# A change to a kernel

A Trainium2 kernel in raw Bass. Each change is traced through the code before it is run; then its result is given, and at the end why.

## The inputs

From the reference program:

~~~python
D_MODEL = 1024
BATCH = 1
SEQ = 512
DEPTH = 1
N_MIXERS = 2
N_ATTN_LAYERS = (DEPTH + N_MIXERS - 1) // N_MIXERS
N_FOURIER_LAYERS = DEPTH // N_MIXERS
N_DIFF_HEADS = 8
DIFF_HEAD_DIM = D_MODEL // N_DIFF_HEADS // 2
DIFF_V_DIM = 2 * DIFF_HEAD_DIM
Q_BLOCK = 128
N_FOURIER_GROUPS = 4
FOURIER_GROUP_DIM = D_MODEL // N_FOURIER_GROUPS
N_EXPERT_GROUPS = 4
EXPERTS_PER_GROUP = 4
N_EXPERTS = N_EXPERT_GROUPS * EXPERTS_PER_GROUP
EXPERT_TOP_K = 2
D_EXPERT = D_MODEL // 2
N_ADA = 6
ADA_INIT_SCALE = 0.5
EPS = 1e-6
DEPTH_2 = 2
N_ATTN_HEADS = 8
HEAD_DIM = D_MODEL // 16
ATTN_DIM = N_ATTN_HEADS * HEAD_DIM
FORGET_BIAS_MEAN = 3.0
POOL_WINDOWS = (2, 4, 8, 16)
N_POOL_GROUPS = len(POOL_WINDOWS)
POOL_GROUP_DIM = D_MODEL // 8
POOL_DIM = N_POOL_GROUPS * POOL_GROUP_DIM
EVEN_IN_DIM = 3 * ATTN_DIM + N_ATTN_HEADS + POOL_DIM
EVEN_MIX_DIM = ATTN_DIM + POOL_DIM
CONV_DIM = D_MODEL
CONV_WIDTH = 31
D_FF = 2816
FFN_CONV_WIDTH = 3
N_EVEN = (DEPTH_2 + 1) // 2
def setup_inputs(seed=0):
    out = dict(first_inputs(seed))
    for name, value in second_inputs(seed + 1).items():
        if name != "x":
            out[name + "_2"] = value
    return out
def setup_inputs(seed=0):
    import zlib
    import numpy as np
    out = dict(_drawn_inputs(seed))
    spreads = {}
    factors = {'norm_mix': 5.969,
     'norm_ffn': 4.306,
     'attn_lam_q1': 200.0,
     'attn_lam_k1': 53.16,
     'attn_lam_q2': 8.0,
     'attn_lam_k2': 8.0,
     'attn_subln': 6.316,
     'router_group_b': 8.0,
     'router_expert_b': 8.0,
     'even_q_norm_g_2': 6.118,
     'even_k_norm_g_2': 4.964,
     'odd_dw_b_2': 3.254,
     'odd_ln_b_2': 6.627,
     'ffn_conv_b_2': 3.172}
    for name, (base, spread) in spreads.items():
        noise = np.random.default_rng([zlib.crc32(name.encode()), seed]).standard_normal(out[name].shape)
        drawn = base * np.exp(spread * noise) if base else spread * noise
        out[name] = __import__('jax').numpy.asarray(drawn.astype(out[name].dtype))
    for name, factor in factors.items():
        out[name] = (out[name] * factor).astype(out[name].dtype)
    return out
~~~

## The kernel

This version passes the check below. Parts that the changes do not touch are left out, as marked.

~~~python
from contextlib import ExitStack
import concourse.bass as bass
from concourse import mybir
F32 = mybir.dt.float32
F32R = mybir.dt.float32r
I32 = mybir.dt.int32
U32 = mybir.dt.uint32
ALU = mybir.AluOpType
ACT = mybir.ActivationFunctionType
AX = mybir.AxisListType
P = 128
T = 512
NT = T // P
D = 1024
KC = D // P
H = 8
DH = 64
NE = 16
NG = 4
# ... lines 20 to 22 left out
FC = FF // P
WIN = (2, 4, 8, 16)
TAPS = 31
SLOTS = 4
AHEAD = 2
RING = 12
# ... lines 29 to 32 left out
MEAN = 6
SUMMED = KC - 2
LATE = 2
COPIES = 2 * NE - LATE
# ... lines 37 to 42 left out
A_GROUPS = 32 // SLOTS
STREAM_B = 180
POOL_TAPS = 9
SHIFTS = 4
GROUPS = P // 32
PE_SETS = 3
# ... lines 49 to 54 stand in the diff
ON_FRESH = (3, 5, 7, 9)
CONV_I = 24
LAM_INIT = 0.2
Q2, K2, U2, OUT2 = 4, 5, 6, 16
GSTEPS = NT * H
SPREAD_AFTER = {15: 4, 16: 5, 18: 6, 19: 7}
# ... lines 61 to 73 left out
CONST = Cols([("eps", 1), ("eps2", 1), ("one", 1), ("pick", NT * P), ("ident", P), ("upto", P), ("before", P), ("dist", 2 * T - P), ("causal", P),
# ... lines 75 to 81 left out
class Stream:
    def __init__(self, sem, name, src, raw, hi, lo, loaded=None, before=0):
        self.src, self.raw, self.hi, self.lo = src, raw, hi, lo
        self.loaded = [sem(f"{name}_loaded{s}") for s in range(SLOTS)] if loaded is None else loaded
        self.before = before
        self.hi_done = sem(f"{name}_hi_done")
        self.lo_done = sem(f"{name}_lo_done")
        self.used = sem(f"{name}_used")
    def load(self, sp, i, c, src_i=None):
        s = c % SLOTS
        j = i if src_i is None else src_i
        src = self.src[j:j + 1, s] if isinstance(j, int) else self.src[bass.ds(j, 1), s]
        sp.wait_ge(self.lo_done, i * SLOTS + (c + 1))
        sp.dma_start(self.raw[:, s, :], src).then_inc(self.loaded[s], 16)
    def split_hi(self, act, i, c):
        s = c % SLOTS
        act.wait_ge(self.loaded[s], i * 16 + (self.before + 16 * (c // SLOTS + 1)))
        act.wait_ge(self.used, i * SLOTS + (c + 1))
        act.activation(self.hi[:, s, :], self.raw[:, s, :], ACT.Copy).then_inc(self.hi_done, 1)
    def split_lo(self, dve, i, c):
        s = c % SLOTS
        dve.wait_ge(self.hi_done, i * SLOTS + (c + 1))
        dve.tensor_tensor(self.lo[:, s, :], self.raw[:, s, :], self.hi[:, s, :].bitcast(F32),
                          ALU.subtract).then_inc(self.lo_done, 1)
    def ready(self, pe, i, c):
# ... lines 107 to 112 left out
class ExpertStream:
    def __init__(self, sem, src, ring, hi, lo, loaded):
        self.src, self.ring, self.hi, self.lo = src, ring, hi, lo
        self.loaded = loaded
        self.hi_done = sem("m_hi_done")
        self.lo_done = sem("m_lo_done")
        self.used = sem("m_used")
    def load(self, sp, base, i, c):
        sp.wait_ge(self.lo_done, base + (c + 1))
        src = self.src[i:i + 1, c] if isinstance(i, int) else self.src[bass.ds(i, 1), c]
        sp.dma_start(self.ring[:, c], src).then_inc(self.loaded[c][0], 16)
    def split_hi(self, act, base, lap, c):
        loaded, before = self.loaded[c % RING]
        act.wait_ge(loaded, lap * 16 + (before + 16 * (c // RING + 1)))
        act.wait_ge(self.used, base + (c + 1))
        act.activation(self.hi[c % PARTS_M], self.ring[:, c % RING], ACT.Copy).then_inc(self.hi_done, 1)
    def split_lo(self, dve, base, c):
        dve.wait_ge(self.hi_done, base + (c + 1))
        dve.tensor_tensor(self.lo[c % PARTS_M], self.ring[:, c % RING], self.hi[c % PARTS_M].bitcast(F32),
                          ALU.subtract).then_inc(self.lo_done, 1)
    def ready(self, pe, base, c):
# ... lines 134 to 138 left out
def build(nc, a, out):
    ctx = ExitStack()
    with ctx:
        def sb(name, shape, dt=F32, stack=ctx):
            return stack.enter_context(nc.sbuf_tensor(name, shape, dt))
        def sem(name):
# ... lines 145 to 155 left out
        with ExitStack() as st:
            tmp = sb("tmp", [P, 4, T], stack=st)
# ... lines 158 to 172 left out
        std, rstd = junk[:, 0], junk[:, 1]
# ... lines 174 to 205 left out
        with ExitStack() as st:
# ... lines 207 to 220 left out
            r_kept = const[:, CONST["before"].start:CONST["before"].start + T]
            sel = const[:, CONST["before"].start:CONST["dist"].stop].rearrange("p (h c) -> p h c", h=H)
# ... lines 223 to 229 left out
        with ExitStack() as st:
            with ExitStack() as st2:
                act_out = sb("act_out", [P, KC, T], stack=st2)
            blocks = act_out[:].rearrange("p k (n c) -> p (k n) c", c=32)
            c_lo = sb("c_lo", [P, KC, T], F32R, stack=st)
            c_hi = sb("c_hi", [P, KC, T], F32R, stack=st)
            conv = sb("conv", [P, KC, T], stack=st)
# ... lines 237 to 242 stand in the diff
        with ExitStack() as st:
            with ExitStack() as st2:
                sb("h_tok_at", [P, KC * T], stack=st2)
                h_tok = sb("h_tok", [P, NT, D], stack=st2)
            y_tok = sb("y_tok", [P, 2, NT, D], stack=st)
            e_x0 = sb("e_x0", [P, D], stack=st)
# ... lines 249 to 256 left out
            e_y0 = sb("e_y0", [P, D], stack=st)
            m_hi = sb("m_hi", [P, PARTS_M - SLOTS, 1024], F32R, stack=st)
            m_lo = sb("m_lo", [P, PARTS_M - SLOTS, 1024], F32R, stack=st)
            e_x = [e_x0, sb("e_x1", [P, D], stack=st)]
            e_y = [e_y0, sb("e_y1", [P, D], stack=st)]
# ... lines 262 to 277 left out
            std_of = tmp[:, 0].rearrange("p (t c) -> p t c", t=NT)
# ... lines 279 to 285 left out
        h_dram = nc.dram_tensor("h_dram", (T, D), F32, kind="Internal").ap()
        s_dram = nc.dram_tensor("s_dram", (1, D), F32, kind="Internal").ap()
        y_dram = nc.dram_tensor("y_dram", (2 * T + LATE, D), F32, kind="Internal").ap()
        c_dram = nc.dram_tensor("c_dram", (H, T), F32, kind="Internal").ap()
        ps = ctx.enter_context(nc.psum_tensor("ps", [P, 8, T], F32))
        SSQ, RB = 7, 6
        def o_bank(h):
            return SSQ if h < 5 or h == H - 1 else h - 5
        def s_bank(g):
            return 0 if g >= CARRY else g % 2 * 2
        def p_bank(m):
# ... lines 297 to 302 stand in the diff
            return g // 8, g % 2, g % 8 // 2
        def turned_at(t):
            return (0, 2, 4, 0)[t]
        R_AT = 2 * P
        LAM_AT = T - 2
        STEPS = NT * H
# ... lines 309 to 312 left out
        def C(name, i=0, w=None):
            s = CONST[name]
            return const[:, s] if w is None else const[:, s.start + i:s.start + i + w]
        def PR(name, i=0, w=None):
            s = PARAM[name]
            return param[:, s] if w is None else param[:, s.start + i:s.start + i + w]
# ... lines 319 to 322 left out
        sa = Stream(sem, "a", a["w_a"], raw, w_hi, w_lo)
        def sems(names):
            return [sem(n) for n in names.split()]
        in_const, in_x, in_x1, in_param, in_c = sems("in_const in_x in_x1 in_param in_c")
        in_ada = [sem(f"in_ada{f}") for f in range(KC)]
        in_late = [sem(f"in_late{s}") for s in range(SLOTS)]
        sb_ = Stream(sem, "b", a["w_b"], raw, w_hi, w_lo, in_late, 16 * KC)
        fetched = [sem(f"fetched{s}") for s in range(2)]
        sm = ExpertStream(sem, a["w_m"], ring, [w_hi[:, s] for s in range(SLOTS)] + [m_hi[:, s] for s in range(PARTS_M - SLOTS)],
# ... lines 332 to 336 left out
        late_done = sem("late_done")
        x_new, sq_done, sq_free = sems("x_new sq_done sq_free")
        std_done, rstd_done, rms_step, rb_done = sems("std_done rstd_done rms_step rb_done")
        t_done, hhi_done, hlo_done = sems("t_done hhi_done hlo_done")
# ... lines 341 to 357 left out
        out_sem = sem("out_sem")
# ... lines 359 to 361 left out
        wf_done = sem("wf_done")
        f_step, f_exp = sems("f_step f_exp")
        negc_done, glu_zero = ones_done, rb_copied
        sel_done = sem("sel_done")
        c_stored, c_spread = in_c, y_loaded
        win_step, mix_step, mixed_done, pool_mm = sems("win_step mix_step mixed_done pool_mm")
        g_ck, g_nck, g_s, g_free, g_nm, g_exp, g_r, g_p = sems(
            "g_ck g_nck g_s g_free g_nm g_exp g_r g_p")
        g_tr, g_pt, g_o, g_hi, g_lo = sems("g_tr g_pt g_o g_hi g_lo")
        tap0, tap1, conv_done, silu2, gv_done, ghi_done, glo_done, down_done = sems(
            "tap0 tap1 conv_done silu2 gv_done ghi_done glo_done down_done")
# ... lines 373 to 378 stand in the diff
        def shifted_rows(p, g, first, sets):
            n = SHIFTS * (sets - 1) + T
            rows = glu[32 * g:32 * (g + 1), p, first:first + n]
            return shifted[:, p, g, 0:n], bass.AP(rows.tensor, rows.offset, [rows.ap[0], [1, SHIFTS], rows.ap[1]])
        block = ctx.enter_context(nc.Block())
        @block.sync
        def _(sp):
# ... lines 386 to 419 left out
            sp.dma_start(shift_read[:], s_dram.broadcast_to([P, D])).then_inc(shift_in, 16)
# ... lines 421 to 469 left out
            def shift_rows_of(q, p, first, sets, groups=GROUPS):
                sp.wait_ge(glu_done, q + 3)
                for g in range(groups):
                    sp.dma_start(*shifted_rows(p, g, first, sets)).then_inc(shifted_in[p], 16)
# ... lines 474 to 493 left out
        def _(act):
            norm = [0]
            def rms_square(n, j, k, ready=None, src=x, sem=x_new):
                if j == 0:
                    sqrt_table()
                if ready is not None:
                    act.wait_ge(sem, ready + j + 1)
                act.wait_ge(sq_free, KC * n + j + 1)
                act.activation(tmp[:, j % 4], src[:, k], ACT.Square).then_inc(sq_done, 1)
            def squares_of_both(ready):
                for j, k in enumerate(LAST_FIRST):
                    act.wait_ge(x_new, ready + j + 1)
                    act.wait_ge(sq_free, KC * 2 + max(4, 2 * j - 2))
                    act.activation(tmp[:, j % 4], x[:, k], ACT.Square).then_inc(sq_done, 1)
            def sqrt_table():
                act.activation(scrap[:, 0:1], ones[:, 0:1], ACT.Sqrt)
            def rms_squares(n, ready=None, src=x, order=range(KC), sem=x_new):
                for j, k in enumerate(order):
                    rms_square(n, j, k, ready, src, sem)
            def gained_hi(k, f, ready):
                act.wait_ge(x_new, ready + k + 1)
                act.activation(h_hi[:, k], x[:, k], ACT.Copy, scale=PR("ffn_norm", f * KC + k, 1)).then_inc(hhi_done, 1)
# ... lines 516 to 525 left out
            def rms_std(n):
                act.wait_ge(sq_free, 4 + KC * (n + 1))
                act.activation(std, ps[:, sum_bank(n), 0:P], ACT.Sqrt, bias=C("eps"), scale=1.0 / D).then_inc(std_done, 1)
# ... lines 529 to 579 left out
            def exps(g, half):
                act.wait_ge(nm_ready, g + 1)
                act.activation(at_p[:, g % 2 * 2 + half], at_p[:, g % 2 * 2 + half], ACT.Exp,
                               bias=at_nm[:, g % 2, half:half + 1],
# ... lines 584 to 734 left out
            def square_qk(i, key):
                bank = 5 if key else 3 if i else SSQ
# ... lines 737 to 739 left out
                act.activation(sq2[:, key], ps[:, bank], ACT.Square).then_inc(b_sq, 1)
            def ln_qk(i, key):
                act.wait_ge(b_ms, 2 * i + key + 1)
                bank = SSQ if i else 2 + key
                act.activation(sq2[:, key], ps[:, bank], ACT.Ln, bias=C("eps")).then_inc(b_ln, 1)
# ... lines 745 to 747 left out
            def evict_u(i):
                sb_.multiplied(act, 0, U2 + 3 * i)
                act.activation(u2[:, i, 16:], ps[:, 1], ACT.Copy).then_inc(u2_done, 1)
            def pooled_hi(g):
                act.wait_ge(pool_mm, g + 1)
                act.activation(a_hi[:, NG + g], ps[:, SSQ], ACT.Copy, scale=PR("pool_scale", g, 1)).then_inc(hhi_done, 1)
            def first_neg_c():
                act.wait_ge(g_ck, 1)
                act.activation(nck[:, 0], ps[:, 0], ACT.Copy).then_inc(g_nck, 1)
            def g_exps(g):
                n = (head_step(g)[2] + 1) * P
                act.wait_ge(g_nm, g + 1)
                act.activation(tmp[:, g % 4, 0:n], tmp[:, g % 4, 0:n], ACT.Exp, bias=at_nm[:, g % 2, 0:1],
                               accum_out=at_sum[:, g % 2, 0:1]).then_inc(g_exp, 1)
            def g_turned(g):
                n = head_step(g)[2] + 1
                act.wait_ge(g_tr, g + 1)
                if g >= 2:
                    act.wait_ge(g_o, g // 2)
                act.activation(pt2[:, g % 2, 0:n].rearrange("p k c -> p (k c)"), ps[:, 4, 0:n * P], ACT.Copy)\
                   .then_inc(g_pt, 1)
            def g_out_hi(both):
                i, q = both // NT, both % NT
                act.wait_ge(g_o, both + 1)
                act.activation(a_hi[:, i, q * P:(q + 1) * P], ps[:, RB, 0:P], ACT.Copy).then_inc(g_hi, 1)
# ... lines 773 to 824 left out
            def ffn_act(f, n, t_at, i0, c0):
                rms_std(n)
                sb_.split_hi(act, i0, c0 + AHEAD)
                def up(it, first):
                    for c in range(SLOTS):
# ... lines 830 to 834 left out
                        act.activation(tmp[:, c], ps[:, c], ACT.Identity,
                                       scale=PR_at("ffn_w", it, 6, 3 * p + (f * 2 + val) * 3 * FC + 2),
                                       bias=PR_at("ffn_b", it, 2, p + (f * 2 + val) * FC)).then_inc(tap0, 1)
                        if val:
                            act.wait_ge(conv_done, it * 4 + (f * 2 * FC + 4 + c))
                            act.activation(tmp[:, c - 1], tmp[:, c - 1], ACT.Silu).then_inc(silu2, 1)
                            act.wait_ge(gv_done, it * 2 + (f * FC + p + 1))
                            at = slice(p, p + 1) if first else bass.ds(it * 2 + p, 1)
                            act.activation(gv_hi[:, at], tmp[:, c:c + 1], ACT.Copy).then_inc(ghi_done, 1)
# ... lines 844 to 858 left out
            def conv_act(it, first, last=False):
                for c in range(SLOTS):
                    if first and c == 1:
                        sb_.split_hi(act, 22, 2 + c + AHEAD)
                    if c % 2:
# ... lines 864 to 866 left out
                        act.activation(sig[:, p], ps[:, c], ACT.Sigmoid).then_inc(sig_done, 1)
# ... lines 868 to 873 left out
                        act.activation(part[:, p], glu[:, p, 0:T], ACT.Identity, bias=PR_at("dw_b", it, 2, p),
                                       scale=PR_at("dw_w", it, 2 * TAPS, p * TAPS)).then_inc(prod_done, 1)
                        for j in range(1, POOL_TAPS):
                            if j in SPLIT_AT:
                                sb_.split_hi(act, it + 22, 2 + c + 3 + SPLIT_AT.index(j))
                            n = p * (POOL_TAPS - 1) + j - 1
                            act.wait_ge(part_step, it * (2 * POOL_TAPS - 2) + (n + 1))
                            act.activation(prod[:, n % 4], glu[:, p, j:j + T], ACT.Copy,
                                           scale=PR_at("dw_w", it, 2 * TAPS, p * TAPS + j)).then_inc(prod_done, 1)
            conv_act(0, True)
# ... lines 884 to 891 stand in the diff
                act.activation(act_out[:, k], tmp[:, k % 4], ACT.Silu, bias=PR("ln_b", k, 1)).then_inc(ln_silu, 1)
                act.wait_ge(ln_silu, k + 1)
                act.activation(c_hi[:, k], act_out[:, k], ACT.Copy).then_inc(hhi_done, 1)
            split_and_square(sb_, 26, 2, KC, 8, 5 * KC, 1, gain=1)
            ffn_act(1, 8, 6 * KC, 28, 2)
        @block.tensor
        def _(pe):
            def rms_sum(n, k, src=None):
                pe.wait_ge(sq_done, KC * n + k + 1)
                sum_of(tmp[:, k % 4] if src is None else src[:, k], 0, k == 0, k == KC - 1, bank=sum_bank(n))
            def sum_of(sq, at, first, end, by=None, bank=SSQ, free=True):
                for t in range(NT):
                    last = pe.matmul(ps[32 * t:32 * (t + 1), bank, at:at + P], ones[:, 0:32] if by is None else by, sq[:, t * P:(t + 1) * P],
                                     start=first, stop=end, skip_group_check=True, tile_position=(0, 32 * t))
                if free:
                    last.then_inc(sq_free, 1)
            def rms_three(n, j):
                if j == SUMMED - 1:
                    pe.wait_ge(sq_free, 4 + KC * n + SUMMED)
                    sum_of(squares_of(n), 0, True, False, bank=sum_bank(n), free=False)
# ... lines 912 to 932 stand in the diff
            def parts_made(k, at):
                pe.wait_ge(hlo_done, at + k + 1)
            def product(dst, w, k, first, last, src_hi=None, src_lo=None):
                hi, lo = w
                a_hi = h_hi[:, k] if src_hi is None else src_hi
                a_lo = h_lo[:, k] if src_lo is None else src_lo
                pe.matmul(dst, hi, a_hi, start=first, stop=False, skip_group_check=True)
                pe.matmul(dst, hi, a_lo, start=False, stop=False, skip_group_check=True)
                return pe.matmul(dst, lo, a_hi, start=False, stop=last, skip_group_check=True)
            def two_products(i, c, banks, at=None, stream=sb_, between=None, src=None):
                stream.ready(pe, i, c + 1)
                for k in range(KC):
# ... lines 945 to 948 left out
                    for n in range(2):
                        last = product(ps[:, banks + n], stream.parts(c + n, k), k, k == 0, k == KC - 1,
                                       *(() if src is None else (src[0][:, k], src[1][:, k])))
# ... lines 952 to 959 left out
            pe.sem_inc(sa.used, SLOTS)
            pe.sem_inc(sq_free, 4)
# ... lines 962 to 964 left out
            pe.wait_ge(rstd_done, 1)
# ... lines 966 to 1013 left out
            def turn_o(h):
                if h == 0:
                    pe.wait_ge(acc_free, 2 * H)
                elif h < 5 or h == H - 1:
                    pe.wait_ge(hlo_done, KC + min(h, 5))
# ... lines 1019 to 1298 left out
            def mean_square(i, key):
# ... lines 1300 to 1306 left out
                bank = SSQ if i else 2 + key
# ... lines 1308 to 1314 left out
            def running_sum():
                pe.wait_ge(f_step, 4)
                first = True
                for t in range(NT):
                    for j in range(t + 1):
                        last = pe.matmul(ps[:, RB, (NT + t) * H:(NT + t + 1) * H], C("upto") if j == t else ones[:],
                                         fl[:, 4, j * H:(j + 1) * H], start=first, stop=(j == t), skip_group_check=True)
                        first = False
# ... lines 1323 to 1373 left out
            def out_part(m, k, last_k=False):
                if m not in began:
# ... lines 1376 to 1378 left out
                    elif m == 3:
                        pe.wait_ge(hlo_done, 3 * KC + NG)
# ... lines 1381 to 1386 left out
                else:
                    pe.wait_ge(hlo_done, 3 * KC + k - NG + 1)
# ... lines 1389 to 1448 left out
            def ffn_pe(f, n, h_at, i0, c0):
                def statistics(k):
# ... lines 1451 to 1453 left out
                    if k == KC - 1:
                        pe.wait_ge(rstd_done, n + 1)
# ... lines 1456 to 1501 left out
            def taps(it, p, last=False):
# ... lines 1503 to 1506 left out
                pe.wait_ge(sq_done, q + (MEAN * KC - 1))
                pe.wait_ge(blocks_done, 1 + (2 if last else 1))
                for n in range(sets):
                    for g in range(GROUPS):
                        done = pe.matmul(ps[32 * g:32 * (g + 1), 4 + p], blocks[:, at + (g * sets + n)],
                                         shifted[:, p, g, SHIFTS * n:SHIFTS * n + T], start=(n == 0), stop=(n == sets - 1),
                                         skip_group_check=True, tile_position=(0, 32 * g))
                done.then_inc(pe_taps, 1)
            def chunk_pair(it, first):
                if first:
                    two_products(22, 2, 0, lambda k: 4 * KC + NG)
                for c in range(2 if first else 0, SLOTS):
                    sb_.ready(pe, it + 22, 2 + c)
# ... lines 1520 to 1523 left out
                    if c == 1:
                        taps(it - 1, 1)
                    if c == 3:
                        taps(it, 0, it == KC // 2 - 1)
            pe.sem_inc(pe_taps, 2)
# ... lines 1529 to 1552 stand in the diff
                                             op0=ALU.mult, op1=ALU.mult).then_inc(t_done, 1)
                def lo(k):
                    dve.wait_ge(hhi_done, h_at + k + 1)
                    if bias is None:
                        ins = dve.tensor_tensor(h_lo[:, k], tmp[:, k % 4], h_hi[:, k].bitcast(F32), ALU.subtract)
                    else:
                        ins = dve.scalar_tensor_tensor(out=h_lo[:, k], in0=tmp[:, k % 4], scalar=bias(k),
                                                       in1=h_hi[:, k].bitcast(F32), op0=ALU.add, op1=ALU.subtract)
                    ins.then_inc(hlo_done, 1)
# ... lines 1562 to 1570 left out
            dve.sem_inc(sa.lo_done, SLOTS)
# ... lines 1572 to 1575 left out
            dve.tensor_scalar(subln[:], PR("subln"), 1.0 - LAM_INIT, None, ALU.mult).then_inc(lam_step, 1)
# ... lines 1577 to 1584 left out
            for k in range(KC):
# ... lines 1586 to 1589 left out
                dve.scalar_tensor_tensor(out=scale1[:, k:k + 1], in0=mod[:, KC + k:KC + k + 1], scalar=1.0,
                                         in1=PR("norm_mix", k, 1), op0=ALU.add, op1=ALU.mult).then_inc(mod_done, 1)
                if k == 0:
                    dve.wait_ge(rb_done, 1)
                    dve.tensor_copy(rb_kept[:], ps[:, RB]).then_inc(rb_copied, 1)
# ... lines 1595 to 1597 left out
                dve.scalar_tensor_tensor(out=tmp[:, k % 4], in0=x[:, k], scalar=scale1[:, k:k + 1], in1=rb_kept[:],
                                         op0=ALU.mult, op1=ALU.mult).then_inc(t_done, 1)
                sa.split_lo(dve, 0, k)
                dve.wait_ge(hhi_done, k + 1)
                dve.scalar_tensor_tensor(out=h_lo[:, k], in0=tmp[:, k % 4], scalar=mod[:, k:k + 1],
                                         in1=h_hi[:, k].bitcast(F32), op0=ALU.add, op1=ALU.subtract).then_inc(hlo_done, 1)
# ... lines 1604 to 1609 left out
            dve.tensor_tensor(neg_lam[:, 0:1], lam_exp[:, 1:2], lam_exp[:, 0:1], ALU.subtract).then_inc(lam_step, 1)
            dve.wait_ge(lam_step, 4)
            dve.tensor_scalar(neg_lam[:, 1:2], neg_lam[:, 0:1], LAM_INIT, None, ALU.subtract).then_inc(lam_step, 1)
# ... lines 1613 to 1629 left out
            def combined(g):
# ... lines 1631 to 1634 left out
                dve.reciprocal(at_r[:, s], at_sum[:, s]).then_inc(r_ready, 1)
# ... lines 1636 to 1648 left out
            def roots_of_o(h0, h1, n):
                dve.wait_ge(o_std_done, n)
                dve.reciprocal(o_r[:, :, h0:h1], o_std[:, :, h0:h1]).then_inc(o_r_done, 1)
# ... lines 1652 to 1656 left out
            def o_lo(h):
                dve.wait_ge(hhi_done, KC + h + 1)
                dve.scalar_tensor_tensor(out=h_lo[:, h], in0=ps[:, o_bank(h)], scalar=subln[:, 0:1],
                                         in1=h_hi[:, h].bitcast(F32), op0=ALU.mult, op1=ALU.subtract)\
                   .then_inc(hlo_done, 1)
# ... lines 1662 to 1895 left out
            dve.tensor_scalar(rms_t[:, 3], ps[:, SSQ, 0:P], C("eps"), None, ALU.mult).then_inc(rms_step, 1)
# ... lines 1897 to 1936 left out
            def normed_qk(i, key):
                bank = 5 if key else 3 if i else SSQ
# ... lines 1939 to 1955 left out
            def g_biased(g):
# ... lines 1957 to 1971 left out
                dve.scalar_tensor_tensor(out=at_nm[:, g % 2, 0:1], in0=at_m[:, g % 2, 0:1], scalar=c, in1=c, op0=ALU.add,
                                         op1=ALU.subtract, reverse1=True).then_inc(g_nm, 1)
            def g_normed(g):
                n = (head_step(g)[2] + 1) * P
                dve.wait_ge(g_exp, g + 1)
                dve.reciprocal(at_r[:, g % 2, 0:1], at_sum[:, g % 2, 0:1]).then_inc(g_r, 1)
# ... lines 1978 to 1980 left out
            def g_out_lo(both):
                i, cols = both // NT, slice(both % NT * P, (both % NT + 1) * P)
                dve.wait_ge(g_hi, both + 1)
                dve.tensor_tensor(a_lo[:, i, cols], ps[:, RB, 0:P], a_hi[:, i, cols].bitcast(F32), ALU.subtract).then_inc(g_lo, 1)
# ... lines 1985 to 2014 left out
            def gained_lo(k, f, h_at):
                dve.wait_ge(hhi_done, h_at + k + 1)
                dve.scalar_tensor_tensor(out=h_lo[:, k], in0=x[:, k], scalar=PR("ffn_norm", f * KC + k, 1),
                                         in1=h_hi[:, k].bitcast(F32), op0=ALU.mult, op1=ALU.subtract).then_inc(hlo_done, 1)
# ... lines 2019 to 2031 left out
            def ffn_dve(f, n, h_at, i0, c0):
                rms_spread(n)
                sb_.split_lo(dve, i0, c0 + AHEAD)
                dve.sem_inc(t_done, KC)
                dve.wait_ge(rb_done, n + 1)
                dve.tensor_copy(r_kept, ps[:, RB]).then_inc(r_kept_done, 1)
# ... lines 2038 to 2043 left out
                def up(it, first):
                    for c in range(SLOTS):
# ... lines 2046 to 2051 left out
                        for tap in (1, 0):
# ... lines 2053 to 2055 left out
                            dve.scalar_tensor_tensor(
                                out=tmp[:, c, back:], in0=ps[:, c, 0:T - back],
                                scalar=PR_at("ffn_w", it, 6, 3 * p + (f * 2 + val) * 3 * FC + tap),
                                in1=tmp[:, c, back:], op0=ALU.mult, op1=ALU.add).then_inc(tap1 if tap else conv_done, 1)
                        if val:
                            dve.wait_ge(silu2, it * 2 + (f * FC + p + 1))
                            dve.wait_ge(conv_done, it * 4 + (f * 2 * FC + 4 + c + 1))
                            dve.tensor_tensor(tmp[:, c], tmp[:, c - 1], tmp[:, c], ALU.mult).then_inc(gv_done, 1)
# ... lines 2064 to 2079 left out
            dve.sem_inc(conv_done, 4)
            dve.sem_inc(glo_done, 2)
# ... lines 2082 to 2084 left out
            dve.sem_inc(glu_done, 2)
            rms_spread(5)
            sb_.split_lo(dve, 22, 2 + AHEAD)
            dve.wait_ge(rb_done, 6)
# ... lines 2089 to 2091 left out
            def taps_dve(it, p):
                q = it * 2 + p
                own, fresh = ps[:, 4 + p:5 + p], ps[:, RB:RB + 1]
                before = {}
                dve.wait_ge(pe_taps, q + 3)
                for n in range(DVE_TAPS):
                    j = TAPS - DVE_TAPS + n
                    on = n in ON_FRESH
                    if on in before:
                        dve.wait_ge(dve_tap, q * DVE_TAPS + (before[on] + 1))
                    elif on:
                        dve.wait_ge(part_done, q + 3)
                    acc = fresh if on else own
                    src = part[:, p:p + 1] if on and on not in before else acc
                    if n in LO_AT:
                        sb_.split_lo(dve, it + 22, 2 + p * 2 + 6 + LO_AT.index(n))
                    dve.scalar_tensor_tensor(out=at(conv, q) if n == ON_FRESH[-1] else acc, in0=glu[:, p:p + 1, j:j + T], scalar=PR_at("dw_w", it, 2 * TAPS, p * TAPS + j),
                                             in1=src, op0=ALU.mult, op1=ALU.add).then_inc(dve_tap, 1)
                    before[on] = n
                dve.wait_ge(dve_tap, (q + 1) * DVE_TAPS)
                dve.tensor_tensor(at(conv, q), at(conv, q), own, ALU.add).then_inc(sq_done, 1)
            def next_taps():
                q, p = KC - 2, 0
                dve.wait_ge(part_done, q + 3)
                dve.scalar_tensor_tensor(out=conv[:, q], in0=glu[:, p, TAPS - 2:TAPS - 2 + T], scalar=PR("dw_w", q * TAPS + TAPS - 2, 1),
                                         in1=part[:, p], op0=ALU.mult, op1=ALU.add).then_inc(dve_tap, 1)
                dve.wait_ge(pe_taps, q + 3)
                dve.scalar_tensor_tensor(out=ps[:, 4], in0=glu[:, p, TAPS - 1:TAPS - 1 + T], scalar=PR("dw_w", q * TAPS + TAPS - 1, 1),
# ... lines 2120 to 2125 stand in the diff
                dve.wait_ge(sq_done, MEAN * KC + KC - 1)
                for n in range(LAST_TAPS):
                    j = TAPS - LAST_TAPS + n
                    src, w, acc = glu[:, p, j:j + T], PR("dw_w", q * TAPS + j, 1), fresh[n % 2]
                    if n >= 2:
                        dve.wait_ge(dve_tap, before + n - 1)
                        ins = dve.scalar_tensor_tensor(out=conv[:, q] if n == LAST_TAPS - 1 else acc, in0=src, scalar=w, in1=acc,
                                                       op0=ALU.mult, op1=ALU.add)
                    elif n:
                        ins = dve.tensor_scalar(acc, src, w, None, ALU.mult)
# ... lines 2136 to 2144 stand in the diff
                for c in range(SLOTS):
                    if first and c == 1:
                        sb_.split_lo(dve, 22, 2 + c + AHEAD)
                    if c % 2:
                        p = c // 2
                        q = it * 2 + p
                        dve.wait_ge(sig_done, q + 1)
                        dve.wait_ge(part_done, q + 1)
                        dve.tensor_tensor(glu[:, p, TAPS - 1:], ps[:, c - 1], sig[:, p], ALU.mult).then_inc(glu_done, 1)
                        if first and p == 0:
# ... lines 2155 to 2158 left out
                        elif p:
                            taps_dve(it, 0)
                        elif not first:
                            taps_dve(it - 1, 1)
            conv_pair(0, True)
            with dve.Fori(1, KC // 2 - 1) as it:
# ... lines 2165 to 2187 stand in the diff
        def _(pool):
            def settle(slot):
                return pool.tensor_tensor(pool_carrier[:, slot:slot + 1], C("one"), C("one"), ALU.mult)
            def add_squares(n):
                total = squares_of(n)
                for j in range(1, SUMMED):
                    pool.wait_ge(sq_done, KC * n + j + 1)
                    if j > 1:
                        pool.wait_ge(sq_free, 4 + KC * n + j)
                    pool.tensor_tensor(total, tmp[:, 0] if j == 1 else total, tmp[:, j % 4], ALU.add).then_inc(sq_free, 2 if j == 1 else 1)
            pool.wait_ge(ada_step, 2 * 6)
            pool.memset(o[:, NT - 1], 0.0).then_inc(zeroed, 1)
            pool.sem_inc(idx_ready, 1)
# ... lines 2201 to 2240 left out
            with pool.Fori(0, n_rounds) as r:
                pool.wait_ge(slot_idx, r * 3 + 3)
                done = r * COPIES
# ... lines 2244 to 2270 left out
            def window(g, d):
                n, w = g * (g + 1) // 2 + d, 2 ** d
                src = u2[:, g] if d == 0 else win[:, g] if (g - d) % 2 else win_tmp[:]
# ... lines 2274 to 2287 left out
            pool.sem_inc(part_done, 2)
            pool.sem_inc(part_step, 4)
# ... lines 2290 to 2296 left out
            def summed(it, p):
                for j in range(1, POOL_TAPS):
                    n = p * (POOL_TAPS - 1) + j - 1
                    pool.wait_ge(prod_done, it * (2 * POOL_TAPS) + (p * POOL_TAPS + j + 1))
                    pool.wait_ge(part_step, it * (2 * POOL_TAPS - 2) + (n + 4))
                    pool.tensor_tensor(part[:, p], prod[:, n % 4], part[:, p], ALU.add).then_inc(part_step, 1)
                pool.wait_ge(part_step, it * (2 * POOL_TAPS - 2) + (p * (POOL_TAPS - 1) + (POOL_TAPS - 1) + 4))
                settle(p).then_inc(part_done, 1)
            with pool.Fori(0, KC // 2 - 1) as it:
# ... lines 2306 to 2311 stand in the diff
    p, c = np.arange(P)[:, None], np.arange(32)[None, :]
    w = w.reshape(TAPS, KC, GROUPS, 32)
    def of(q, first, sets):
        return w[first:first + SHIFTS * sets, q].reshape(sets, SHIFTS, GROUPS, 32).transpose(3, 1, 2, 0).reshape(P, -1)
    return np.concatenate([(p // SHIFTS == c).astype(np.float32)] + [of(q, POOL_TAPS, PE_SETS) for q in range(KC - 2)]
                          + [of(KC - 2, POOL_TAPS, NEXT_SETS), of(KC - 1, 0, LAST_SETS)], 1)
# ... lines 2318 to 2320 left out
def constants():
# ... lines 2322 to 2326 left out
    f[:, CONST["before"]] = p < c
# ... lines 2328 to 2419 left out
~~~

## The check

Each version is built for the chip and then run in the instruction-level simulator with its race detector on. The run must end, and the outputs must be finite and agree with the reference within bounds. A version can fail by a data race, a semaphore race, a deadlock, NaN or inf, wrong values, a read of memory that it has not written, or a refusal by the build. The simulator fills memory that was never written with NaN and refuses most reads of bytes that still belong to an earlier tile.

## Change 1, to the kernel above

~~~diff
--- before.py
+++ after.py
@@ -49,6 +49,7 @@
 NEXT_SETS = 5
 LAST_SETS = 6
 DVE_TAPS = TAPS - POOL_TAPS - SHIFTS * PE_SETS
+POOL_CENTRES, CENTRED, BEFORE_LAST = 4, [0, 4, 5, 1, 6, 2, 3, 7], 3
 LAST_TAPS = TAPS - SHIFTS * LAST_SETS
 SPLIT_AT = (4, 6)
 LO_AT = (4, 7)
@@ -237,6 +238,7 @@
             prod = sb("prod", [P, 4, T], stack=st)
             sig = sb("sig", [P, 2, T], stack=st)
             part = sb("part", [P, 2, T], stack=st)
+            m_kept, d_mean, d_mean_sq, d_var = sig[:, 0], part[:, 1, 0:P], part[:, 1, P:2 * P], part[:, 1, 2 * P:3 * P]
             shifted = sb("shifted", [P, 2, GROUPS, SHIFTS * (LAST_SETS - 1) + T], stack=st)
             glu = sb("glu", [P, 2, TAPS - 1 + T], stack=st)
             taps_w = sb("taps_w", [P, 32 + GROUPS * (PE_SETS * (KC - 2) + NEXT_SETS + LAST_SETS)], stack=st)
@@ -297,6 +299,8 @@
             return 2 + m if m < 2 else 4 + m % 2
         def squares_of(n):
             return {4: win_tmp[:, 0:T], 8: prod[:, 0]}[n]
+        def square_at(j):
+            return tmp[:, j] if j < 4 else prod[:, j - 4]
         def sum_bank(n):
             return 2 if n == 4 else SSQ
         def head_step(g):
@@ -373,6 +377,7 @@
         z_done, r_kept_done = sems("z_done r_kept_done")
         pe_taps = sem("pe_taps")
         taps_in, blocks_done = w2_in, sel_done
+        m_spread, d_squared, m_rows, d_new = g_tr, g_pt, g_nm, g_exp
         shifted_in = [sem(f"shifted_in{p}") for p in range(2)]
         sig_done, glu_done, dve_tap, prod_done, part_step, part_done, centred, ln_silu = sems(
             "sig_done glu_done dve_tap prod_done part_step part_done centred ln_silu")
@@ -884,8 +889,20 @@
             with act.Fori(1, KC // 2 - 1) as it:
                 conv_act(it, False)
             conv_act(KC // 2 - 1, False, True)
-            rms_squares(7, ready=0, src=conv, sem=centred)
-            rms_std(7)
+            sqrt_table()
+            act.wait_ge(m_spread, GSTEPS + 1)
+            act.activation(m_kept, ps[:, 0], ACT.Copy).then_inc(d_squared, 1)
+            for j, k in enumerate(CENTRED):
+                if k < POOL_CENTRES:
+                    act.wait_ge(d_new, GSTEPS + k + 1)
+                elif k < KC - 1:
+                    act.wait_ge(centred, k - POOL_CENTRES + 1)
+                else:
+                    act.wait_ge(sq_done, KC * (MEAN + 1))
+                act.activation(square_at(j), conv[:, k], ACT.Square).then_inc(d_squared, 1)
+            act.sem_inc(sq_done, KC)
+            act.wait_ge(m_rows, GSTEPS + 3)
+            act.activation(std, d_var, ACT.Sqrt, bias=C("eps")).then_inc(std_done, 1)
             sb_.split_hi(act, 26, 2 + AHEAD)
             for k in range(KC):
                 act.wait_ge(t_done, 5 * KC + k + 1)
@@ -912,21 +929,20 @@
                 elif j >= SUMMED:
                     pe.wait_ge(sq_done, KC * n + j + 1)
                     sum_of(tmp[:, j % 4], 0, False, j == KC - 1, bank=sum_bank(n))
-            def spread(rows, bank):
+            def spread(rows, bank, done=rb_done):
                 for t in range(NT):
                     last = pe.matmul(ps[:, bank, t * P:(t + 1) * P], C("pick", t * P, P), rows, start=True, stop=True,
                                      skip_group_check=True)
-                last.then_inc(rb_done, 1)
+                last.then_inc(done, 1)
             def unread(n):
                 for _ in range(n):
                     pe.matmul(ps[:, 2], C("ident"), const[:, 0:T], start=True, stop=True, skip_group_check=True)
             def rms_sums(n, src=None, first=0):
                 for k in range(first, KC):
-                    if k == KC - 1 and n != MEAN:
+                    if k == KC - 1:
                         unread(1)
                     rms_sum(n, k, src)
-                if n != MEAN:
-                    unread(2)
+                unread(2)
                 pe.wait_ge(rstd_done, n + 1)
                 spread(rstd, RB)
                 unread(4)
@@ -1529,24 +1545,32 @@
             chunk_pair(0, True)
             for it in range(1, KC // 2):
                 chunk_pair(it, False)
-            for k in range(KC - 2):
+            for k in range(KC - 1):
                 rms_sum(MEAN, k, conv)
             pe.wait_ge(glu_done, KC + 2)
-            unread(2)
+            unread(1)
+            pe.wait_ge(m_rows, GSTEPS + 1)
+            spread(rstd, 0, m_spread)
             taps(KC // 2 - 1, 1, True)
-            rms_sums(MEAN, src=conv, first=KC - 2)
-            rms_sums(7)
+            for j in range(KC):
+                if j == BEFORE_LAST:
+                    pe.wait_ge(sq_done, KC * (MEAN + 1))
+                    sum_of(conv[:, KC - 1], 0, True, True)
+                pe.wait_ge(d_squared, GSTEPS + 1 + j + 1)
+                sum_of(square_at(j), 0, j == 0, j == KC - 1, bank=1)
+            pe.wait_ge(rstd_done, MEAN + 1)
+            spread(d_mean, 3)
+            unread(1)
+            pe.wait_ge(rstd_done, 8)
+            spread(rstd, RB)
+            unread(4)
             project(26, 2, 5 * KC, 8, 5 * KC + NG)
             ffn_pe(1, 8, 6 * KC + NG, 28, 2)
         @block.vector
         def _(dve):
-            def rms_spread(n, mean=False):
-                if mean:
-                    dve.wait_ge(sq_free, 4 + KC * (n + 1))
-                    dve.tensor_scalar(rstd, ps[:, SSQ, 0:P], 1.0 / D, None, ALU.mult).then_inc(rstd_done, 1)
-                else:
-                    dve.wait_ge(std_done, n + 1 - (n > MEAN))
-                    dve.reciprocal(rstd, std).then_inc(rstd_done, 1)
+            def rms_spread(n):
+                dve.wait_ge(std_done, n + 1 - (n > MEAN))
+                dve.reciprocal(rstd, std).then_inc(rstd_done, 1)
             def normalise(h_at, gain, bias=None, after={}):
                 def chunk(k):
                     dve.scalar_tensor_tensor(out=tmp[:, k % 4], in0=x[:, k], scalar=gain(k), in1=ps[:, RB],
@@ -2120,6 +2144,8 @@
                                          in1=ps[:, 4], op0=ALU.mult, op1=ALU.add).then_inc(dve_tap, 1)
                 dve.wait_ge(dve_tap, q * DVE_TAPS + 2)
                 dve.tensor_tensor(conv[:, q], conv[:, q], ps[:, 4], ALU.add).then_inc(sq_done, 1)
+            def less_mean(k, bank=0):
+                dve.tensor_tensor(conv[:, k], conv[:, k], ps[:, bank], ALU.subtract).then_inc(centred, 1)
             def last_taps():
                 q, p, before = KC - 1, 1, (KC - 2) * DVE_TAPS + 2
                 fresh = ps[:, RB], ps[:, 4]
@@ -2136,9 +2162,18 @@
                     else:
                         ins = dve.tensor_scalar(acc, src, w, PR("dw_b", q, 1), ALU.mult, ALU.add)
                     ins.then_inc(dve_tap, 1)
+                    if n == 1:
+                        dve.wait_ge(sq_free, 4 + KC * MEAN + KC - 1)
+                        dve.tensor_scalar(rstd, ps[:, SSQ, 0:P], 1.0 / (D - P), None, ALU.mult).then_inc(m_rows, 1)
                 dve.wait_ge(dve_tap, before + LAST_TAPS)
                 dve.tensor_tensor(conv[:, q], conv[:, q], fresh[1], ALU.add).then_inc(dve_tap, 1)
+                dve.wait_ge(m_spread, GSTEPS + 1)
+                less_mean(POOL_CENTRES)
                 dve.wait_ge(dve_tap, before + LAST_TAPS + 1)
+                dve.tensor_tensor(conv[:, q], conv[:, q], ps[:, 0], ALU.subtract).then_inc(dve_tap, 1)
+                for k in range(POOL_CENTRES + 1, KC - 1):
+                    less_mean(k)
+                dve.wait_ge(dve_tap, before + LAST_TAPS + 2)
                 dve.wait_ge(pe_taps, q + 3)
                 dve.tensor_tensor(conv[:, q], conv[:, q], ps[:, 5], ALU.add).then_inc(sq_done, 1)
             def conv_pair(it, first, last=False):
@@ -2165,23 +2200,31 @@
                 conv_pair(it, False)
             conv_pair(KC // 2 - 1, False, True)
             last_taps()
-            rms_spread(MEAN, mean=True)
+            dve.wait_ge(sq_free, 4 + KC * (MEAN + 1))
+            dve.tensor_scalar(d_mean, ps[:, SSQ, 0:P], 1.0 / D, None, ALU.mult).then_inc(rstd_done, 1)
+            dve.wait_ge(rstd_done, MEAN + 1)
+            dve.tensor_tensor(d_mean_sq, d_mean, d_mean, ALU.mult).then_inc(m_rows, 1)
+            dve.wait_ge(m_rows, GSTEPS + 2)
+            dve.wait_ge(sq_free, 4 + KC * (MEAN + 2))
+            dve.scalar_tensor_tensor(out=d_var, in0=ps[:, 1, 0:P], scalar=1.0 / D, in1=d_mean_sq,
+                                     op0=ALU.mult, op1=ALU.subtract).then_inc(m_rows, 1)
+            rms_spread(7)
             dve.wait_ge(rb_done, MEAN + 1)
+            for k in range(2):
+                less_mean(k, 3)
+            dve.wait_ge(rb_done, 8)
             for k in range(KC):
-                dve.tensor_tensor(conv[:, k], conv[:, k], ps[:, RB], ALU.subtract).then_inc(centred, 1)
-            rms_spread(7)
+                if k >= 4:
+                    dve.wait_ge(ln_silu, k - 3)
+                dve.wait_ge(centred, KC - 1 - POOL_CENTRES + k + 1)
+                dve.scalar_tensor_tensor(out=tmp[:, k % 4], in0=conv[:, k], scalar=PR("ln_g", k, 1), in1=ps[:, RB],
+                                         op0=ALU.mult, op1=ALU.mult).then_inc(t_done, 1)
+                if k + 2 < KC:
+                    less_mean(k + 2, 3)
+                if k == 1:
+                    dve.wait_ge(hhi_done, 5 * KC + NG + 1)
+                    dve.tensor_tensor(c_lo[:, 0], act_out[:, 0], c_hi[:, 0].bitcast(F32), ALU.subtract).then_inc(hlo_done, 1)
             sb_.split_lo(dve, 26, 2 + AHEAD)
-            dve.wait_ge(rb_done, 8)
-            for k in range(KC + 2):
-                if k < KC:
-                    if k >= 4:
-                        dve.wait_ge(ln_silu, k - 3)
-                    dve.scalar_tensor_tensor(out=tmp[:, k % 4], in0=conv[:, k], scalar=PR("ln_g", k, 1), in1=ps[:, RB],
-                                             op0=ALU.mult, op1=ALU.mult).then_inc(t_done, 1)
-                if k >= 2:
-                    dve.wait_ge(hhi_done, 5 * KC + NG + k - 1)
-                    dve.tensor_tensor(c_lo[:, k - 2], act_out[:, k - 2], c_hi[:, k - 2].bitcast(F32), ALU.subtract)\
-                       .then_inc(hlo_done, 1)
             add_projected(26, 2, 1)
             ffn_dve(1, 8, 6 * KC + NG, 28, 2)
         @block.gpsimd
@@ -2306,6 +2349,13 @@
                 for p in range(2):
                     summed(it, p)
             summed(KC // 2 - 1, 0)
+            pool.wait_ge(d_squared, GSTEPS + 1)
+            for k in range(POOL_CENTRES):
+                pool.tensor_tensor(conv[:, k], conv[:, k], m_kept, ALU.subtract).then_inc(d_new, 1)
+            for k in range(1, KC):
+                pool.wait_ge(hlo_done, 5 * KC + NG + k)
+                pool.wait_ge(hhi_done, 5 * KC + NG + k + 1)
+                pool.tensor_tensor(c_lo[:, k], act_out[:, k], c_hi[:, k].bitcast(F32), ALU.subtract).then_inc(hlo_done, 1)
             add_squares(8)
 def tap_blocks(w):
     import numpy as np
~~~

### Trace

1. The diff, in order.
 - Constants: POOL_CENTRES = 4, CENTRED, BEFORE_LAST = 3.
 - Views: m_kept on `sig[:, 0]`; d_mean, d_mean_sq, d_var on `part[:, 1]`; square_at(j) over tmp slots 0-3 and prod slots 0-3.
 - Semaphore aliases: m_spread = g_tr, d_squared = g_pt, m_rows = g_nm, d_new = g_exp.
 - ACT: copies bank 0 to m_kept, squares eight conv chunks, adds KC to sq_done, takes the root of d_var.
 - PE: spread gains a semaphore. Seven conv chunks are summed into SSQ (bank 7), spread into bank 0, then come the last taps, eight square sums into bank 1, chunk 7's sum into SSQ at j == 3, and spreads into banks 3 and RB.
 - DVE: rms_spread loses its mean form; less_mean is new; last_taps subtracts the partial mean; the tail computes d_mean and d_var, then normalises.
 - Pool: centres chunks 0-3 and makes c_lo for chunks 1-7.

2. The arithmetic. m' is the sum of chunks 0-6 over D - P = 896 channels. After subtracting m', chunks 0-6 sum to zero, so the mean of the shifted data is sum(d7)/D. The new `sum_of(conv[:, KC - 1], 0, True, True)` with start=True is meant to leave exactly sum(d7) in SSQ, and `d_mean` multiplies it by 1/D. The variance is sum(d²)/D - d_mean². The intended formula is right.

3. Alias bases. GSTEPS = NT*H = 32. g_tr, g_pt, g_nm and g_exp each count one per head step in the printed lines, so they start here at 32. m_rows goes 33 (partial mean), 34 (d_mean_sq), 35 (d_var), and ACT waits for 35. d_squared goes 33 for m_kept, then 34 to 41 for squares j = 0 to 7; PE waits for GSTEPS+1+j+1 = 34+j. d_new goes 33 to 36. All agree.

4. Is the order of squares free of a cycle? CENTRED is 0,4,5,1,6,2,3,7. Chunks 4, 5, 6 wait for centred 1, 2, 3, which last_taps issues. Chunk 7 waits for sq_done 56, the last add of last_taps. That add waits for pe_taps, which PE issues after spreading bank 0 and before the square loop. That spread needs m_rows 33, issued in last_taps at n == 1 after sq_free 59. PE reaches 59 by summing chunks 0-6. No cycle appears.

5. Overwritten buffers. m_kept overwrites `sig[:, 0]`: its last reader is DVE's gating multiply, and PE waits `glu_done, KC + 2` before the spread that precedes m_kept. prod slots: DVE waited part_done 8 (q = 6) in next_taps, after the final `summed(KC // 2 - 1, 0)`. The first prod square, j = 4 on chunk 6, waits for centred 3, later on DVE. `part[:, 1]`: its q = 5 user finished in earlier taps, and the dve_tap waits of last_taps pass those. rstd is rewritten by the reciprocal after PE's bank 0 spread, whose completion DVE saw through m_spread. These close.

6. sq_free, counted by hand. PE starts with `pe.sem_inc(sq_free, 4)` and each earlier group adds KC. At MEAN = 6 the base is 4 + 48 = 52. The seven `rms_sum(MEAN, k, conv)` bring it to 59, which matches DVE's `4 + KC * MEAN + KC - 1`. Next comes the square loop:
 - j = 0: `sum_of(square_at(0), ... bank=1)` makes 60.
 - j = 1: 61. j = 2: 62.
 - j = 3: `pe.wait_ge(sq_done, KC * (MEAN + 1))`, then chunk 7's sum into SSQ makes 63, then the square makes 64.
 - j = 7: 68 = 4 + KC*(MEAN+2).
 The last value matches the d_var wait.

7. Which increment frees the d_mean read? DVE has `dve.wait_ge(sq_free, 4 + KC * (MEAN + 1))`, which is 60, then reads `ps[:, SSQ, 0:P]`. Value 60 belongs to square j = 0 in bank 1; the SSQ sum arrives only at 63. In the removed code 60 was the completion of the eighth conv chunk's sum. With three square sums placed before chunk 7's sum, it no longer is.

8. Does another edge order the two? PE's SSQ matmuls wait for sq_done 56, raised by DVE's last add. The d_mean read follows that add on DVE with only the sq_free wait between. m_rows, rstd_done and m_spread give no edge from the SSQ matmuls to the read. Square 0 needs only Pool's chunk 0, square 4 only centred 1, and square 5 only centred 2, so 60 can stand long before the last add. DVE may then read while PE's four start=True matmuls into bank 7 are just being released. The read gives the seven-chunk sum, or collides in the bank. The Trainium skill's PSUM page says two engines on one bank × quadrant must be kept apart by semaphore.

9. Could all increments still be safe because PE is in order? In-order completion makes 60 precede chunk 7's sum rather than follow it, so it confirms the gap. All increments here come from PE, so the value is not ambiguous between engines; the memory access is what is unordered.

10. Bank 0: ACT's m_kept copy and DVE's `less_mean(POOL_CENTRES)` both wait only for m_spread 33 and both read bank 0. That PSUM page counts reads against reads as a collision too. Whether the detector counts this is open; it would fall in the same class.

11. The remaining tail. centred reaches 3 in last_taps, and less_mean(0) and (1) make 4 and 5. The loop waits for 4+k, matching in-order issue with less_mean(k+2). hlo_done for c_lo goes 45 on DVE, then Pool from k = 1 waits for 44+k. Pool's operands are all SBUF. DVE's less_mean has one PSUM input. tmp is rewritten only after 68. These close.

12. Weighing. The d_mean read of bank 7 lacks any order with chunk 7's sum, on every schedule, and the bank 0 double read points to the same class. Wrong values would follow only if the detector let it by. The forecast is a data race.

Verdict before the run: it fails with a data race (chance of passing: 4 in 100).

### Result

The version failed with a data race.

~~~text
PsumBankConflict: PSUM bank conflict (core 0): DVE READ(ps) and the earlier Activation READ(ps) both use PSUM bank 0, partitions 0-31, and nothing orders them: the earlier instruction is Activation instruction #960 and engine DVE is only synchronized with Activation instructions through #956.
Prior Instruction I-2648 : ACT Activation wait:S[g_tr]>=33 out=[dt.float32@sig_set:[[1024, 128], [1, 512]]] in=[dt.float32@ps_set:[[4096, 128], [1, 512]], 0, 1, 0] func=ActivationFunctionType.Copy  update:S[g_pt]++1
Current Instruction I-10988 : DVE TensorTensor wait:S[g_tr]>=33 out=[dt.float32@conv_set+2048:[[4096, 128], [1, 512]]] in=[dt.float32@conv_set+2048:[[4096, 128], [1, 512]], dt.float32@ps_set:[[4096, 128], [1, 512]]] op=AluOpType.subtract  update:S[centred]++1
~~~

## Trying a fix

Step 10 found it: I-2648 is ACT's `m_kept` copy, I-10988 DVE's `less_mean(POOL_CENTRES)`; both wait only for g_tr 33, and both read bank 0. DVE needs ACT's g_pt 33. Steps 7 and 8 show a second gap: `d_mean` must wait for 63, not 60.

~~~diff
--- before.py
+++ after.py
@@ -2169,4 +2169,5 @@
                 dve.tensor_tensor(conv[:, q], conv[:, q], fresh[1], ALU.add).then_inc(dve_tap, 1)
                 dve.wait_ge(m_spread, GSTEPS + 1)
+                dve.wait_ge(d_squared, GSTEPS + 1)
                 less_mean(POOL_CENTRES)
                 dve.wait_ge(dve_tap, before + LAST_TAPS + 1)
@@ -2201,5 +2202,5 @@
             conv_pair(KC // 2 - 1, False, True)
             last_taps()
-            dve.wait_ge(sq_free, 4 + KC * (MEAN + 1))
+            dve.wait_ge(sq_free, 4 + KC * (MEAN + 1) + BEFORE_LAST)
             dve.tensor_scalar(d_mean, ps[:, SSQ, 0:P], 1.0 / D, None, ALU.mult).then_inc(rstd_done, 1)
             dve.wait_ge(rstd_done, MEAN + 1)
~~~

The copy raises d_squared to 33, so DVE's bank 0 reads follow it; the copy needs only PE's spread, so no cycle appears. Three squares and chunk 7's sum bring sq_free to 63 before `d_mean` is read, and 63 needs nothing issued after that read. The remaining risk is bank 3: `less_mean(k + 2, 3)` still reads it after c_lo chunk 0 releases PE's projection, whose banks are in left-out lines. Chance of passing: 72 in 100.

The patched version passed the check.

The run confirms the patched order on bank 0; no run, and none on a chip, tested the `sq_free` hunk alone. The patch cures the fault and gives up the overlap of the two bank 0 reads; the kept `m_spread` wait is redundant. The forecast's "needs only PE's spread" is false: on ACT's queue the copy also follows `sqrt_table()` and the last `conv_act`. The bank 3 worry was a guess at left-out lines; no conflict was reported.

## Why change 1 failed

The Trainium skill's PSUM page gives the rule: two different engines on one bank and 32-partition quadrant must be kept apart, reads against reads included. It measures an error status and mostly wrong read data, so overlapping reads would go wrong on a chip (not run). Before the change no `m_kept` copy read the bank beside DVE. For the second race, a count guards a read only if it includes the producing sum; in the removed order it did.

The trace in hindsight. The forecast of a data race was right, but its leading cause was not the reported one. Step 12 ranked the `d_mean` read of bank 7 first; the message names the bank 0 double read, which stands earlier in DVE's program. Step 10 had that pair and its shared wait, yet left it at "Whether the detector counts this is open"; the result settles that it does.

The race of steps 6 to 9 is real by the recount: 52 + 7 = 59, square 0 makes 60, chunk 7's sum 63. No message shows it, and the patched version closes it with `+ BEFORE_LAST`. One number is false: step 5 gives DVE's wait in `next_taps` as `part_done` 8, but `dve.wait_ge(part_done, q + 3)` with q = 6 waits for 9, which is Pool's opening 2 plus seven sums: six from the loop over `it` = 0 to 2 and one from `summed(KC // 2 - 1, 0)`. Its conclusion that the prod slots are free stands. Step 3's base of 32 rests partly on left-out lines; the pass of the patched version agrees with it.

To carry over. When a change lets two engines read one PSUM bank and quadrant after the same producer's semaphore, check that one read is ordered after the other's completion, by its own wait or through a chain of waits. When sums are reordered on a counting semaphore, recount which increment meets each old wait.
